# A change to a kernel

A Trainium2 kernel in Tile. Each change is traced through the code before it is run; then its result is given, and at the end why.

## The inputs

From the reference program:

~~~python
D_MODEL = 1024
BATCH = 1
SEQ = 128
DEPTH = 2
DEC_BATCH = 1
DEC_SEQ = 256
PAST_LEN = 128
GRID_W = 64
N_MIXERS = 2
N_S5_LAYERS = (DEPTH + 1) // 2
N_LRU_LAYERS = DEPTH // 2
S5_GROUP = 16
S5_GROUPS = D_MODEL // S5_GROUP
S5_STATE = 64
LRU_WIDTH = D_MODEL
LRU_BLOCKS = 16
LRU_BLOCK = LRU_WIDTH // LRU_BLOCKS
LRU_C = 8.0
CONV_W = 4
CONV_LEFT = 2
D_FF = 2816
ALPHA = (2.0 * DEPTH) ** 0.25
BETA = (8.0 * DEPTH) ** -0.25
LN_EPS = 1e-5
F32 = jnp.float32
kernel_name = "hybrid_s5_rglru_macaron_diffusion_step"
~~~

The reference program's inputs, by name, type and shape:

~~~text
x_prompt: float32 [1, 128, 1024]
x_sample: float32 [1, 256, 1024]
c: float32 [1, 1024]
state_s5: float32 [1, 1, 2, 2, 64, 64]
state_lru: float32 [1, 1, 2, 1024]
c_ctx: float32 [1024]
ada_w: float32 [2, 1024, 9216]
ada_b: float32 [2, 9216]
ln_g: float32 [2, 3, 1024]
ln_b: float32 [2, 3, 1024]
ffn_w_up: float32 [2, 2, 1024, 5632]
ffn_w_down: float32 [2, 2, 2816, 1024]
s5_w_in: float32 [1, 1024, 1024]
s5_a_re: float32 [1, 2, 64, 64]
s5_a_im: float32 [1, 2, 64, 64]
s5_log_dt: float32 [1, 2, 64]
s5_b_re: float32 [1, 64, 64, 16]
s5_b_im: float32 [1, 64, 64, 16]
s5_c_re: float32 [1, 64, 16, 64]
s5_c_im: float32 [1, 64, 16, 64]
s5_d: float32 [1, 1024]
s5_w_glu: float32 [1, 1024, 2048]
lru_w_in: float32 [1, 1024, 2048]
lru_conv_w: float32 [1, 4, 1024]
lru_conv_b: float32 [1, 1024]
lru_w_a: float32 [1, 2, 16, 64, 64]
lru_b_a: float32 [1, 2, 1024]
lru_w_x: float32 [1, 2, 16, 64, 64]
lru_b_x: float32 [1, 2, 1024]
lru_lambda: float32 [1, 2, 1024]
lru_w_out: float32 [1, 1024, 1024]
~~~

## The kernel

This version passes the check below. Parts that the changes do not touch are left out, as marked.

~~~python
from contextlib import ExitStack
import numpy as np
import concourse.bass as bass
from concourse import mybir
F32 = mybir.dt.float32
F32R = mybir.dt.float32r
I32 = mybir.dt.int32
ET = mybir.EngineType
AF = mybir.ActivationFunctionType
OP = mybir.AluOpType
PSUM = bass.MemoryType.PSUM
DRAM = bass.MemoryType.DRAM
D = 1024
NP, NS = 128, 256
N = NP + NS
KT = 8
FT = 22
ALPHA = 4.0 ** 0.25
EPS = 1e-5
Q = 8
NC_ = 49
ADA_BUFS = 3
NX = N + 4
CP = 64
LAG = 22
ADAS = 4, 2
COLS = ((0, NP, 0), (NP, N, 1))
def vw(t, off, dims, p0=0, np_=None):
    ps, n = t.ap[0]
    n = n if np_ is None else np_
    return bass.AP(t.tensor, t.offset + p0 * ps + off, [[ps, n]] + [list(d) for d in dims])
def backbone(ctx, tc, a, o):
    nc = tc.nc
    V, S, G, PE = nc.vector, nc.scalar, nc.gpsimd, nc.tensor
    def pool(name, bufs=1, **k):
        return ctx.enter_context(tc.tile_pool(name=name, bufs=bufs, **k))
    def phase(st, name, side="left"):
        return st.enter_context(tc.tile_pool(name=name, bufs=1, side=side, reuse_waits="tile"))
    const = pool("const")
# ... lines 40 to 45 left out
    scr = pool("scr", 2)
    sml = pool("sml", 2)
# ... lines 48 to 50 left out
    def psum():
        return mmp.tile([128, 512], F32, name="mm", tag="mm")
    def psaux():
        return aux.tile([128, 512], F32, name="aux", tag="aux")
    def wtile():
        return scr.tile([128, N], F32, name="w", tag="w", bufs=4)
    cond = const.tile([128, KT, 38], F32, name="cond")
    nc.sync.dma_start(cond, a["cond"])
    mod = {}
    for l in range(2):
        for s in range(3):
            mod[l, s] = const.tile([128, 3, KT, 2], F32, name=f"mod{l}{s}")
    def ada_chunks():
        for l in range(2):
            for s in range(3):
                shift_scale = [[(0, tp), (1, tp)] for tp in range(4)] if (l, s) == (0, 0) else \
                    [[(kind, tp) for tp in range(4)] for kind in (0, 1)]
                for group in shift_scale + [[(2, tp) for tp in range(4)]]:
                    for j in range(len(group)):
                        for kh in range(2):
                            yield l, s, group, j, kh
    ada_todo = list(ada_chunks())
    ada_loaded = []
    ada_done = set()
    ada_acc = [None, None, 0]
    ada_pend = []
    ada_extra = [None, 0, 0]
    def ada_room(pool, bufs):
        assert not any(x[2] for x in ada_loaded)
        ada_extra[:] = pool, bufs, 0
    def ada_load(cap=99, q=nc.gpsimd):
        while ada_todo and len(ada_loaded) < min(cap, ADA_BUFS + ada_extra[1]):
            extra = ada_extra[2] < ada_extra[1]
            pool = ada_extra[0] if extra else adp
            w = pool.tile([128, 4, 256], F32, name="adaw", tag="adaw", bufs=ada_extra[1] if extra else ADA_BUFS)
            ada_extra[2] += extra
            c = ada_todo.pop(0)
            l, s, group, j, kh = c
            kind, tp = group[j]
            q.dma_start(w, a["ada_w"][l, s, kind * 4 + tp, kh])
            ada_loaded.append((c, w, extra))
    def ada_fill(n=1, load=True, bank=psaux, flush=True):
        for _ in range(n):
            if not ada_loaded:
                return
            (l, s, group, j, kh), w, extra = ada_loaded.pop(0)
            ada_extra[2] -= extra
            if kh == 0:
                if flush:
                    ada_flush(bank)
                ada_acc[0] = bank()
            acc = ada_acc[0]
            for q in range(4):
                PE.matmul(acc[32 * q:32 * q + 32, :256], cond[:, kh * 4 + q, 6 - 2 * j:38 - 2 * j], w[:, q, :],
                          start=kh == 0, stop=kh == 1, tile_position=(0, 32 * q))
            if load:
                ada_load()
            if kh == 1:
                if j == 0:
                    ada_acc[1] = evp.tile([128, 256], F32, name="adae", tag="adae")
                    S.activation(ada_acc[1], acc[:, :256], AF.Copy)
                else:
                    V.tensor_tensor(ada_acc[1], ada_acc[1], acc[:, :256], op=OP.add)
                if j == len(group) - 1:
                    ada_pend.append((l, s, group, ada_acc[1]))
    def ada_flush(bank=psaux):
        while ada_pend:
            l, s, group, ev = ada_pend.pop(0)
            ps = bank()
            n = len(group)
            for c in range(2):
                PE.matmul(ps[:, 8 * c:8 * c + 8], ev[:, 128 * c:128 * c + 128], sel, start=True, stop=True)
            t = lambda k, tp: k * 8 + tp * 2
            t0, dt = t(*group[0]), t(*group[1]) - t(*group[0])
            V.tensor_tensor(vw(mod[l, s], 2 * t0, [[2, 2], [2 * dt, n], [1, 2]]), vw(ps, 0, [[8, 2], [2, n], [1, 2]]),
                            vw(ada_b, (l * 3 + s) * 24 + t0, [[1, 2], [dt, n], [0, 2]]), op=OP.add)
            ada_done.update((l, s, *x) for x in group)
    def ada_need(l, s, kinds=(0, 1, 2), tps=range(4)):
        while True:
            need = [x for x in ((l, s, k, t) for k in kinds for t in tps) if x not in ada_done]
            if not need:
                return
            if any((l, s, *x) in need for p in ada_pend for x in p[2] if p[:2] == (l, s)) or not ada_loaded:
                ada_flush()
            else:
                ada_fill(load=ada_extra[0] is None)
                if ada_extra[0] is not None:
                    ada_load(len(ada_loaded) + len(ada_todo) - 128, q=nc.sync)
    def load_const(name):
        t = const.tile(list(a[name].shape), F32, name="c_" + name)
        nc.sync.dma_start(t, a[name])
        return t
    fst = ExitStack()
    ada_room(phase(fst, "ada0"), 6)
    ada_load(4, nc.sync)
    sel = load_const("sel")
    ada_b = load_const("ada_b")
    S.activation(cond, cond, AF.Silu)
    r = act.tile([128, KT, N], F32, name="r")
    def load_x(*ks):
        for k in ks:
            nc.sync.dma_start(r[:, k, :], a["x"][k])
    load_x(0, 1)
    posr = load_const("posr")
    ones = const.tile([128, 128], F32, name="ones")
    G.memset(ones, 1.0)
    zero = const.tile([1, 32], F32R, name="zero")
    G.memset(zero.bitcast(F32), 0.0)
    omean = const.tile([128, 1], F32, name="omean")
    G.memset(omean, 1.0 / D)
    hh = act.tile([128, KT, 392], F32R, name="hh")
    hl = act.tile([128, KT, 392], F32R, name="hl")
    lag = const.tile([128, 6, KT], F32, name="lag")
    lab = const.tile([128, 6, KT], F32, name="lab")
    def fetched(src, n):
        raw = rawp.tile([128, 1024], F32, name="raw", tag="raw")
        nc.sync.dma_start(raw[:, :n], src)
        return raw
    def split_raw(raw, n, E=S):
        hi = hip.tile([128, 1024], F32R, name="hi", tag="hi")
        lo = lop.tile([128, 1024], F32R, name="lo", tag="lo")
        if E is S:
            S.activation(hi[:, :n], raw[:, :n], AF.Copy)
        else:
            E.tensor_copy(hi[:, :n], raw[:, :n])
        V.tensor_tensor(lo[:, :n], raw[:, :n], hi[:, :n], op=OP.subtract)
        return hi, lo
    def stream(src, n):
        return split_raw(fetched(src, n), n)
    def mm3(ps, w, c, xh, xl, start, stop):
        hi, lo = w
        PE.matmul(ps, hi[:, c:c + 128], xh, start=start, stop=False)
        PE.matmul(ps, hi[:, c:c + 128], xl, start=False, stop=False)
        PE.matmul(ps, lo[:, c:c + 128], xh, start=False, stop=stop)
    def load_pairs(srcs):
        return [[stream(src[:, kh * 1024:kh * 1024 + 1024], 1024) for src in srcs] for kh in range(2)]
    def pairs(w, n, xh, xl, at={}):
        ps = [(psum(), psum()) for _ in w[0]]
        for k in range(KT):
            if k in at:
                at[k]()
            for i, t in enumerate(w[k // 4]):
                for ag in range(2):
                    mm3(ps[i][ag][:, :n], t, k % 4 * 256 + ag * 128, xh[:, k, :n], xl[:, k, :n], k == 0, k == KT - 1)
        return ps
    def load_singles(srcs):
        return [stream(src, 1024) for src in srcs]
    def singles(w, n, xh, xl, at={}):
        ps = [psum() for _ in w]
        for k in range(KT):
            if k in at:
                at[k]()
            for i, t in enumerate(w):
                mm3(ps[i][:, :n], t, k * 128, xh[:, k, :n], xl[:, k, :n], k == 0, k == KT - 1)
        return ps
    def params(i, t0=0, t1=KT, out=None):
        m = mod[divmod(i, 3)]
        if out is None:
            out = (sml.tile([128, KT, 2], F32, name="gs", tag="gs"), sml.tile([128, KT, 2], F32, name="bs", tag="bs"))
# ... lines 210 to 219 left out
    def split_act(src, k, n):
        S.activation(hh[:, k, :n], src, AF.Copy)
        V.tensor_tensor(hl[:, k, :n], src, hh[:, k, :n], op=OP.subtract)
    def modulate(k, gs, bs):
        h = wtile()
        for c0, c1, g in COLS:
            S.activation(h[:, c0:c1], r[:, k, c0:c1], AF.Identity, bias=bs[:, k, g:g + 1], scale=gs[:, k, g:g + 1])
        split_act(h, k, N)
    class Norm:
        def __init__(self, i):
            self.i = i
            self.sums = (scr.tile([128, N], F32, name="sum1", tag="sum1", bufs=1),
                         scr.tile([128, N], F32, name="sum2", tag="sum2", bufs=1))
            self.st = ExitStack()
            if i < 5:
                ada_need(*divmod(i + 1, 3), kinds=(0, 1))
                self.gs, self.bs = params(i + 1)
                pp = phase(self.st, f"pre{i}", side="right")
                self.ph = pp.tile([128, KT, NX], F32R, name="ph")
                self.pl = pp.tile([128, KT, NX], F32R, name="pl")
# ... lines 240 to 243 left out
        def add(self, m):
# ... lines 245 to 248 left out
            else:
                sq = wtile()
                S.activation(sq, r[:, m, :], AF.Square)
                V.tensor_tensor(s1, s1, r[:, m, :], op=OP.add)
                V.tensor_tensor(s2, s2, sq, op=OP.add)
            if self.i < 5:
                w = wtile()
                for c0, c1, g in COLS:
                    V.tensor_scalar(w[:, c0:c1], r[:, m, c0:c1], self.gs[:, m, g:g + 1], None, op0=OP.mult)
                S.activation(self.ph[:, m, :N], w, AF.Copy)
                V.tensor_tensor(self.pl[:, m, :N], w, self.ph[:, m, :N], op=OP.subtract)
        def pre(self, load, group, srcs, n, then):
            w = [load(srcs[j:j + n]) for j in range(0, len(srcs), n)]
            ps = group(w[0], NX, self.ph, self.pl, {4: self.stats})
            for j, x in enumerate(w[1:]):
                ps = ps + group(x, NX, self.ph, self.pl, {} if j else {2: self.spread})
            nxt = load(then)
            self.rest()
            return ps, nxt
        def stats(self):
            st = psaux()
            for j in range(2):
                for c in range(3):
                    PE.matmul(st[:, j * 3 + c:j * 3 + c + 1], self.sums[j][:, 128 * c:128 * c + 128], omean,
                              start=True, stop=True)
            t = lambda n, w=3: sml.tile([128, w], F32, name=n, tag=n)
            mv, t3, y3, nv, nm = t("mv", 6), t("t3"), t("y3"), t("nv"), t("nm")
            V.tensor_copy(mv, st[:, 0:6])
            V.tensor_tensor(t3, mv[:, 0:3], mv[:, 0:3], op=OP.mult)
            V.tensor_tensor(t3, mv[:, 3:6], t3, op=OP.subtract)
            V.tensor_scalar(t3, t3, 0.0, EPS, op0=OP.max, op1=OP.add)
            V.tensor_scalar(nv, t3, -0.5, None, op0=OP.mult)
            V.tensor_scalar(t3.bitcast(I32), t3.bitcast(I32), 1, None, op0=OP.logical_shift_right)
            V.tensor_scalar(y3.bitcast(I32), t3.bitcast(I32), -1, 0x5F3759DF, op0=OP.mult, op1=OP.add)
            for _ in range(3):
                V.tensor_tensor(t3, y3, y3, op=OP.mult)
                V.tensor_tensor(t3, t3, nv, op=OP.mult)
                V.scalar_tensor_tensor(y3, t3, 1.5, y3, op0=OP.add, op1=OP.mult)
            V.scalar_tensor_tensor(nm, mv[:, 0:3], -1.0, y3, op0=OP.mult, op1=OP.mult)
            self.y3, self.nm = y3, nm
        def spread(self):
            y3, nm = self.y3, self.nm
            self.rs = scr.tile([128, N], F32, name="rs", tag="rs", bufs=1)
            self.ms = scr.tile([128, N], F32, name="ms", tag="ms", bufs=1)
            for j, (v, dst) in enumerate(((y3, self.rs), (nm, self.ms))):
                dg = wtile()
                for c in range(3):
                    V.tensor_scalar(dg[:, c * 128:c * 128 + 128], ident, v[:, c:c + 1], None, op0=OP.mult)
                ps = psaux()
                PE.matmul(ps[:, :N], ones, dg, start=True, stop=True)
                S.activation(dst, ps[:, :N], AF.Copy)
        def rest(self):
            i = self.i
            for k in range(KT):
                V.tensor_tensor(r[:, k, :], r[:, k, :], self.rs, op=OP.mult)
                V.tensor_tensor(r[:, k, :], r[:, k, :], self.ms, op=OP.add)
                modulate(k, self.gs, self.bs)
                G.tensor_scalar(r[:, k, :], r[:, k, :], lag[:, i, k:k + 1], lab[:, i, k:k + 1],
                                op0=OP.mult, op1=OP.add)
        def final(self):
            i = self.i
            for k in range(KT):
                E = G if k in (2, 5) else V
                E.tensor_tensor(r[:, k, :], r[:, k, :], self.rs, op=OP.mult)
                E.tensor_tensor(r[:, k, :], r[:, k, :], self.ms, op=OP.add)
                y = wtile()
                S.activation(y, r[:, k, :], AF.Identity, bias=ln_b[:, i, k:k + 1], scale=ln_g[:, i, k:k + 1])
                nc.sync.dma_start(o["y"][k], y)
        def apply(self, ps):
            gw = sml.tile([128, 4], F32, name="gw", tag="gw", bufs=4)
            V.tensor_copy(gw, ps[:, N:NX])
            t = wtile()
            V.tensor_tensor(t, ps[:, :N], self.rs, op=OP.mult)
            for c0, c1, g in COLS:
                V.scalar_tensor_tensor(t[:, c0:c1], self.ms[:, c0:c1], gw[:, g:g + 1], t[:, c0:c1],
                                       op0=OP.mult, op1=OP.add)
            return t, (gw[:, 2:3], gw[:, 3:4])
        def close(self):
            self.st.close()
    def ffn(i, splits, prev, side, before_last=None, first=None):
        l, s3 = divmod(i, 3)
        s = 0 if s3 == 0 else 1
        last = len(splits) - 1
        gate = sml.tile([128, KT, 2], F32, name="gate", tag="gate")
        nf0 = sum(splits[:1])
        zs = []
        def finish(z):
            zh = zp.tile([128, N], F32R, name="zh", tag="zh", bufs=max(splits))
            zl = zp.tile([128, N], F32R, name="zl", tag="zl", bufs=max(splits))
            S.activation(zh, z, AF.Copy)
            V.tensor_tensor(zl, z, zh, op=OP.subtract)
            zs.append((zh, zl))
        def evac(pa, pg):
            sl = scr.tile([128, N], F32, name="sl", tag="sl")
            z = wtile()
            S.activation(sl, pg[:, :N], AF.Silu)
            V.tensor_tensor(z, sl, pa[:, :N], op=OP.mult)
            finish(z)
        def evac_pre(pa, pg):
            sl = scr.tile([128, N], F32, name="sl", tag="sl")
            tg, bg = prev.apply(pg)
            ta, ba = prev.apply(pa)
            for c0, c1, g in COLS:
                S.activation(sl[:, c0:c1], tg[:, c0:c1], AF.Silu, bias=bg[g])
            for c0, c1, g in COLS:
                V.scalar_tensor_tensor(ta[:, c0:c1], ta[:, c0:c1], ba[g], sl[:, c0:c1], op0=OP.add, op1=OP.mult)
            finish(ta)
# ... lines 356 to 402 left out
    etd = dram.tile([16, 128, 1024], F32, name="etd")
    gd = dram.tile([16, 128, 1024], F32, name="gd")
    kd = dram.tile([2048, 240], F32, name="kd")
    td = dram.tile([128, 64, 128], F32, name="td")
    ud = dram.tile([KT, Q, 16, 8, NC_], F32, name="ud")
    yd = dram.tile([KT, Q, 16, 8, NC_], F32, name="yd")
    a8 = const.tile([128, 2, 2, 64], F32, name="a8")
    PI2 = (1.5703125, 4.837512969970703125e-4, 7.54978995489188e-8)
    MAGIC = 12582912.0
    def vexp(out, x, k, p):
        V.tensor_scalar(x, x, -87.0, 88.0, op0=OP.max, op1=OP.min)
        V.tensor_scalar(k, x, 1.4426950408889634, MAGIC, op0=OP.mult, op1=OP.add)
        V.tensor_scalar(k, k, MAGIC, None, op0=OP.subtract)
# ... lines 416 to 421 left out
        V.tensor_tensor(p, p, x, op=OP.mult)
        V.tensor_tensor(p, p, x, op=OP.mult)
        V.tensor_tensor(p, p, x, op=OP.add)
        V.tensor_scalar(p, p, 1.0, None, op0=OP.add)
        V.tensor_scalar(k, k, MAGIC + 127.0, None, op0=OP.add)
        V.tensor_scalar(k.bitcast(I32), k.bitcast(I32), 23, None, op0=OP.logical_shift_left)
        V.tensor_tensor(out, p, k, op=OP.mult)
    def s5_tables(gp_):
        par = gp_.tile([128, 192], F32, name="s5par")
        nc.sync.dma_start(par, a["s5a"])
        dsk = gp_.tile([128, 16], F32, name="s5dsk")
        nc.sync.dma_start(dsk, a["s5d"])
        mask = gp_.tile([128, 16], F32, name="s5mask")
        nc.sync.dma_start(mask, a["s5mask"])
        are, aim, ldt = par[:, 0:64], par[:, 64:128], par[:, 128:192]
        dt, mag, ang, kq, rr, z, sn, cs, t0, t1 = [gp_.tile([128, 64], F32, name=f"s5t{j}") for j in range(10)]
        vexp(dt, ldt, t0, t1)
        V.tensor_tensor(z, dt, are, op=OP.mult)
        vexp(mag, z, t0, t1)
        V.tensor_tensor(ang, dt, aim, op=OP.mult)
        yield
        V.tensor_scalar(t0, ang, 2.0 / np.pi, MAGIC, op0=OP.mult, op1=OP.add)
        V.tensor_scalar(kq, t0, MAGIC, None, op0=OP.subtract)
# ... lines 445 to 447 left out
        V.tensor_tensor(z, rr, rr, op=OP.mult)
        V.tensor_scalar(t0, z, -1.9515295891e-4, 8.3321608736e-3, op0=OP.mult, op1=OP.add)
        V.tensor_tensor(t0, t0, z, op=OP.mult)
        V.scalar_tensor_tensor(t0, t0, -1.6666654611e-1, z, op0=OP.add, op1=OP.mult)
        V.tensor_tensor(t0, t0, rr, op=OP.mult)
        V.tensor_tensor(sn, t0, rr, op=OP.add)
        V.tensor_scalar(t0, z, 2.443315711809948e-5, -1.388731625493765e-3, op0=OP.mult, op1=OP.add)
        V.tensor_tensor(t0, t0, z, op=OP.mult)
        V.scalar_tensor_tensor(t0, t0, 4.166664568298827e-2, z, op0=OP.add, op1=OP.mult)
        V.tensor_tensor(t0, t0, z, op=OP.mult)
        V.scalar_tensor_tensor(t0, z, -0.5, t0, op0=OP.mult, op1=OP.add)
        V.tensor_scalar(cs, t0, 1.0, None, op0=OP.add)
        V.tensor_scalar(t0, kq, 0.25, -0.375, op0=OP.mult, op1=OP.add)
        V.tensor_scalar(t0, t0, MAGIC, None, op0=OP.add)
        V.tensor_scalar(t0, t0, MAGIC, None, op0=OP.subtract)
        V.scalar_tensor_tensor(kq, t0, -4.0, kq, op0=OP.mult, op1=OP.add)
        V.tensor_scalar(t0, kq, 2.0, None, op0=OP.is_equal)
        V.tensor_scalar(t1, kq, 0.0, None, op0=OP.is_equal)
        V.tensor_tensor(t1, t1, t0, op=OP.subtract)
        V.tensor_scalar(t0, kq, 3.0, None, op0=OP.is_equal)
        V.tensor_scalar(ang, kq, 1.0, None, op0=OP.is_equal)
        V.tensor_tensor(ang, ang, t0, op=OP.subtract)
        V.tensor_tensor(rr, sn, t1, op=OP.mult)
        V.tensor_tensor(z, cs, ang, op=OP.mult)
        V.tensor_tensor(rr, rr, z, op=OP.add)
        V.tensor_tensor(z, cs, t1, op=OP.mult)
        V.tensor_tensor(t0, sn, ang, op=OP.mult)
        V.tensor_tensor(z, z, t0, op=OP.subtract)
        pw = gp_.tile([128, 2, 9, 64], F32, name="s5pw", tag="gch", bufs=2)
# ... lines 477 to 481 left out
        tp = gp_.tile([128, 2, 640], F32, name="s5tp")
        tq = gp_.tile([128, 640], F32, name="s5tq")
        def cmul(outr, outi, ar, ai, br, bi, dims):
            p = [vw(tp, j * 640, dims) for j in range(2)]
            V.tensor_tensor(p[0], ar, br, op=OP.mult)
            V.tensor_tensor(p[1], ai, bi, op=OP.mult)
            V.tensor_tensor(outr, p[0], p[1], op=OP.subtract)
            V.tensor_tensor(p[0], ar, bi, op=OP.mult)
            V.tensor_tensor(p[1], ai, br, op=OP.mult)
            V.tensor_tensor(outi, p[0], p[1], op=OP.add)
        for h in (1, 2, 4):
            P = lambda ri, e: vw(pw, ri * 576 + e * 64, [[64, h], [1, 64]])
            B = lambda ri: vw(pw, ri * 576 + h * 64, [[0, h], [1, 64]])
            cmul(P(0, h + 1), P(1, h + 1), P(0, 1), P(1, 1), B(0), B(1), [[64, h], [1, 64]])
        V.tensor_tensor(t0, are, are, op=OP.mult)
        V.tensor_tensor(t1, aim, aim, op=OP.mult)
        V.tensor_tensor(t0, t0, t1, op=OP.add)
# ... lines 499 to 501 left out
        V.tensor_tensor(t0, mag, are, op=OP.mult)
        V.tensor_tensor(t1, ang, aim, op=OP.mult)
        V.tensor_tensor(t0, t0, t1, op=OP.add)
        V.tensor_tensor(sn, t0, dt, op=OP.mult)
        V.tensor_tensor(t0, ang, are, op=OP.mult)
        V.tensor_tensor(t1, mag, aim, op=OP.mult)
        V.tensor_tensor(t0, t0, t1, op=OP.subtract)
        V.tensor_tensor(cs, t0, dt, op=OP.mult)
# ... lines 510 to 513 left out
        pe = gp_.tile([128, 2, 8, 64], F32, name="s5pe")
        pg = gp_.tile([128, 2, 10, 64], F32, name="s5pg")
# ... lines 516 to 523 left out
        def build_e(ch):
            g0 = ch * 4
            bc = gp_.tile([128, 4, 64], F32, name="s5bc", tag="bc", bufs=2)
            nc.sync.dma_start(bc, a["s5bc"][ch])
            ncr = gp_.tile([128, 64], F32, name="s5ncr", tag="ncr")
            V.tensor_scalar(ncr, bc[:, 2, :], -1.0, None, op0=OP.mult)
            bb = gp_.tile([128, 2, 80], F32, name="s5bb", tag="bb", bufs=2)
# ... lines 531 to 535 left out
            E = gp_.tile([128, 4, 2, 128], F32, name="s5E", tag="ech")
# ... lines 537 to 541 left out
        def build_g(ch, bc, ncr):
            g0 = ch * 4
            Gt = gp_.tile([128, 4, 2, 160], F32, name="s5G", tag="gch", bufs=2)
# ... lines 545 to 557 left out
        def store_e(ch, E):
            eo = gp_.tile([128, 1024], F32, name="s5eo", tag="eo")
            for j in range(2):
                pt = psum()
                for b in range(4):
                    PE.transpose(pt[:, b * 128:b * 128 + 128], E[:, j * 2 + b // 2, b % 2, :], ident)
                S.activation(eo[:, j * 512:j * 512 + 512], pt, AF.Copy)
                yield
            nc.gpsimd.dma_start(etd[ch], eo)
        def taps(ch, bb, Gt):
# ... lines 568 to 574 left out
            ks = gp_.tile([128, 240], F32, name="s5ks", tag="ks")
# ... lines 576 to 584 left out
        for ch in range(16):
# ... lines 586 to 592 left out
            cur = nxt
            yield
        for s in range(Q):
            nc.gpsimd.dma_start(td[16 * s:16 * s + 16],
                                kd.rearrange("(g j) c -> j g c", j=32)[0:16, :, (7 - s) * 16:(7 - s) * 16 + 128])
        yield
    gen = [None]
    def beside(slots, limit, soon=0):
        n = limit - 144 + len(ada_todo) + len(ada_loaded)
        c = [0, 0]
        def side():
            c[0] += 1
            if gen[0] is None and c[0] > slots:
                return
            if c[1] < n and (c[0] * n >= (c[1] + 1) * slots or c[1] < soon and c[0] % 2 == 0):
                c[1] += 1
                ada_fill()
            elif gen[0] is not None:
                with tc.high_priority(offset=-120):
                    next(gen[0], None)
        return side
    est = ExitStack()
    early = []
    def s5(i, prev):
        l, s3 = divmod(i, 3)
        with ExitStack() as st:
            sa = phase(st, "s5a")
            Ut = sa.tile([128, 64 * NC_ + 16], F32, name="s5U")
            G.memset(Ut[:, 64 * NC_:], 0.0)
            U = Ut[:, :64 * NC_].rearrange("p (g c) -> p g c", c=NC_)
            ucols = lambda g, w=CP: Ut[:, g * NC_:g * NC_ + w]
            def stage():
                return sa.tile([128, Q, NC_], F32, name="s5stg", tag="stg", bufs=3)
# ... lines 626 to 656 left out
            with ExitStack() as st2:
                sp = phase(st2, "s5b")
                init = sp.tile([128, 128], F32, name="s5init")
                nc.gpsimd.dma_start(init, a["s5s0"])
                sb = sp.tile([128, 50, 2, 64], F32, name="s5sb")
                G.memset(sb[:, 0], 0.0)
                def on_act(o, i):
                    S.activation(o, i, AF.Copy)
                def inputs(b):
                    if b < 4:
                        et = early[b]
                    else:
                        et = rawp.tile([128, 1024], F32, name="raw", tag="raw")
# ... lines 670 to 683 left out
                def steps(E, g0, n):
                    for k in range(32):
                        f0, ns = (k, 2) if k < 16 else (17 + k, 1)
                        av = lambda j: vw(a8, j * 128 + g0, [[0, ns], [64, 2], [1, n]])
                        sv = lambda o, d: vw(sb, f0 * 128 + g0 + o, [[17 * 128, ns], [d, 2], [1, n]])
                        new = wtile if E is V else (lambda: sp.tile([128, 4 * n], F32, name="s5p", tag="p", bufs=2))
                        p1, p2 = (vw(new(), 0, [[2 * n, ns], [n, 2], [1, n]]) for _ in range(2))
                        yield E.tensor_tensor(p1, av(0), sv(0, 64), op=OP.mult)
                        yield E.tensor_tensor(p2, av(1), sv(64, -64), op=OP.mult)
                        yield E.tensor_tensor(sv(128, 64), sv(128, 64), p1, op=OP.add)
                        yield E.tensor_tensor(sv(128, 64), sv(128, 64), p2, op=OP.add)
                al = {}
                def al_tiles():
                    for m in range(8):
                        p_, tag = ((hip, "hi"), (lop, "lo"))[m % 2]
                        al[m] = p_.tile([128, 1024], F32R, name="al", tag=tag).bitcast(F32)
                        G.memset(al[m][:, NC_ * 16:], 0.0)
                def align(copy, m, c0, n, s0, dr, d):
                    copy(vw(al[m], c0 * 16, [[16, n], [8, 2], [1, 8]], 64 * d, 64),
                         vw(sb, s0 * 128 + m * 8, [[128 * dr, n], [64, 2], [1, 8]], 64 * d, 64))
                def direct(m):
                    py = psum() if m < 6 else psaux()
                    tt = rawp.tile([128, 1024], F32, name="raw", tag="raw")
                    nc.sync.dma_start(tt.rearrange("p (g c) -> p g c", c=128), td[:, m * 8:m * 8 + 8, :])
                    PE.matmul(py, vw(zero, 0, [[0, 128]]), vw(zero, 0, [[0, 512]]), start=True, stop=False)
                    for g in range(8):
                        PE.matmul(py[:, g * CP:g * CP + CP], tt[:, g * 128:g * 128 + 128],
                                  ucols(m * 8 + g), start=False, stop=False)
                    return py
                def outputs(m, py):
                    gt = [rawp.tile([128, 1024], F32, name="raw", tag="raw") for _ in range(2)]
                    for j in range(2):
                        nc.sync.dma_start(gt[j], gd[m * 2 + j])
                    for g in range(8):
                        for ri in range(2):
                            c0 = ((g % 4) * 2 + ri) * 128
                            PE.matmul(py[:, g * CP:g * CP + CP], gt[g // 4][:, c0:c0 + 128],
                                      vw(al[m], ri * 8 + g, [[16, CP]]), start=False, stop=g == 7 and ri == 1)
                    Y = sp.tile([128, 8, NC_], F32, name="s5Y", tag="Y", bufs=3)
                    S.activation(Y, vw(py, 0, [[CP, 8], [1, NC_]]), AF.Gelu_apprx_tanh)
                    nc.scalar.dma_start(by_place(yd, m), Y.rearrange("p g c -> p (g c)"))
                def fetch(m):
                    yc = stage()
                    nc.gpsimd.dma_start(yc, by_channel(yd, m))
                    return yc.rearrange("p t c -> p (t c)")
# ... lines 729 to 732 left out
                        def first_part(m):
                            align(on_act, m, 0, 34, 0, 1, 0)
                            align(on_act, m, 0, 16, 15, -1, 1)
                        def second_part(m):
                            align(on_act, m, 34, 15, 34, 1, 0)
                            align(on_act, m, 16, 33, 49, -1, 1)
                        def split(m, e):
                            if e == 0:
                                S.activation(hh[:, m, :392], yc[m], AF.Copy)
                            else:
                                V.tensor_tensor(hl[:, m, :392], yc[m], hh[:, m, :392], op=OP.subtract)
# ... lines 744 to 784 left out
        with ExitStack() as st:
            sg_ = phase(st, "s5g")
            norm = None
            def evac(m, pa, pg):
                sg = sg_.tile([128, 392], F32, name="sg", tag="sg", bufs=2)
                S.activation(sg, pg[:, :392], AF.Sigmoid)
                V.tensor_tensor(sg, sg, pa[:, :392], op=OP.mult)
                for c0, cn, k0, g in ((0, 16, 0, 0), (128, 32, 17, 1)):
                    rv = vw(r, m * N + c0, [[Q, cn], [1, Q]])
                    V.scalar_tensor_tensor(rv, vw(sg, k0, [[1, cn], [NC_, Q]]), gate[:, m, g:g + 1], rv,
                                           op0=OP.mult, op1=OP.add)
            side = beside(8 + 4 * 2, 64)
            for m0, n, ks in ((0, 3, range(8)), (3, 1, (0, 2, 4, 6)), (4, 1, (0, 2, 4, 6)), (5, 1, ()), (6, 1, ()), (7, 1, ())):
                w = load_pairs([a["s5glu"][m0 + j] for j in range(n)])
                pss = pairs(w, 392, hh, hl, {k: side for k in ks})
                if m0 == 0:
                    ada_need(l, s3)
# ... lines 802 to 810 left out
    def lru_params():
        lp = phase(lst, "lrup", side="right")
        par = lp.tile([128, 4, 2, KT], F32, name="lpar")
        nc.sync.dma_start(par, a["lrupar"])
        cw = lp.tile([128, 5, KT], F32, name="lcw")
        nc.sync.dma_start(cw, a["lruconv"])
        lam = par[:, 0]
        t = [lp.tile([128, 2, KT], F32, name=f"lt{j}") for j in range(4)]
        s4, n8 = lp.tile([128, 2, KT], F32, name="ls4"), lp.tile([128, 2, KT], F32, name="ln8")
        V.tensor_scalar(t[0], lam, -1.0, None, op0=OP.mult)
        V.tensor_tensor(t[1], lam, t[0], op=OP.min)
        vexp(t[1], t[1], t[2], t[3])
        V.tensor_scalar(t[2], t[1], 2.0, None, op0=OP.add)
        V.reciprocal(t[2], t[2])
        V.tensor_tensor(t[1], t[1], t[2], op=OP.mult)
        V.tensor_tensor(t[2], t[1], t[1], op=OP.mult)
# ... lines 827 to 830 left out
        V.tensor_tensor(t[3], t[3], t[1], op=OP.mult)
        V.tensor_scalar(t[0], t[0], 0.0, None, op0=OP.max)
        V.scalar_tensor_tensor(t[0], t[3], 2.0, t[0], op0=OP.mult, op1=OP.add)
        V.tensor_scalar(s4, t[0], 4.0, None, op0=OP.mult)
        V.tensor_scalar(n8, t[0], -8.0, None, op0=OP.mult)
        lrp.update(par=par, cw=cw, s4=s4, n8=n8)
    def lru(i, prev):
        l, s3 = divmod(i, 3)
        st = ExitStack()
# ... lines 840 to 842 left out
        xc = la.tile([128, KT, N], F32, name="lxc")
        gt = la.tile([128, KT, N], F32, name="lgt")
        fin = la.tile([128, 2, KT], F32, name="lfin")
        lin = lambda m: a["lruin"][m // 2, :, (m % 2) * 1024:(m % 2) * 1024 + 1024]
        lout = lambda m: a["lruout"][m // 2, :, (m % 2) * 1024:(m % 2) * 1024 + 1024]
        def conv(m, t, b=None):
            if b is not None:
                for c0, c1, g in COLS:
                    S.activation(t[:, c0:c1], t[:, c0:c1], AF.Identity, bias=b[g])
            S.activation(xc[:, m], t[:, :N], AF.Identity, bias=cw[:, 4, m:m + 1], scale=cw[:, 2, m:m + 1])
        def taps(m, t):
            x = xc[:, m]
            for k in (0, 1, 3):
                for c0, c1, _ in COLS:
                    lo, hi = c0 + max(0, 2 - k), c1 - max(0, k - 2)
                    V.scalar_tensor_tensor(x[:, lo:hi], t[:, lo + k - 2:hi + k - 2], cw[:, k, m:m + 1], x[:, lo:hi],
                                           op0=OP.mult, op1=OP.add)
        R, GI, W, LW = {}, {}, {}, {}
        def gate_weights(m):
            LW[m] = rawp.tile([128, 2, 2, 2, 128], F32, name="raw", tag="raw")
            nc.sync.dma_start(LW[m], a["lruw"][m])
        def gates(mm):
            for d in range(2):
                R[mm, d] = lb.tile([128, N], F32, name="lR", tag="lR", bufs=11)
                GI[mm, d] = lb.tile([128, N], F32, name="lG", tag="lG", bufs=11)
                for ax, (dst, bias) in enumerate(((R[mm, d], ba), (GI[mm, d], bx))):
                    ps = psum()
                    PE.matmul(ps[:, :N], LW[mm // 2][:, mm % 2, d, ax, :], xc[:, mm], start=True, stop=True)
                    S.activation(dst, ps[:, :N], AF.Sigmoid, bias=bias[:, d, mm:mm + 1])
            for d in range(2):
                G.tensor_tensor(GI[mm, d], GI[mm, d], xc[:, mm], op=OP.mult)
        def decay(mm):
            for d in range(2):
                W[mm, d] = lb.tile([128, N], F32, name="lW", tag="lW", bufs=5) if d else xc[:, mm]
                A = R[mm, d]
                S.activation(W[mm, d], A, AF.Tanh, scale=s4[:, d, mm:mm + 1])
            for d in range(2):
                A = R[mm, d]
                S.activation(A, A, AF.Exp, scale=n8[:, d, mm:mm + 1])
        def root(mm):
            for d in range(2):
                S.activation(W[mm, d], W[mm, d], AF.Sqrt)
        def scan(mm, E=V):
# ... lines 886 to 900 left out
        def out_split(mm):
            split_act(gt[:, mm, :], mm, N)
        def gelu(m0, ps):
            for j, p in enumerate(ps):
                S.activation(gt[:, m0 - 8 + j, :], p[:, :N], AF.Gelu_apprx_tanh)
        def two(raws):
            return [split_raw(x, 1024, G) for x in raws]
        ps, w = prev.pre(load_singles, singles, [lin(j) for j in range(4)], 2, [lin(j) for j in range(4, 8)])
        raw = lambda m: fetched(lin(m) if m < 16 else lout(m - 16), 1024)
        prod = lambda w: singles(w, N, hh, hl)
        with tc.manual_schedule(engines={ET.DVE, ET.Activation}):
# ... lines 912 to 1003 left out
        norm = None
# ... lines 1005 to 1019 left out
    def gen_done():
        for _ in gen[0]:
            pass
        gen[0] = None
        gst.close()
        ep = phase(est, "s5e", side="right")
        for b in range(4):
            early.append(ep.tile([128, 1024], F32, name="s5e", tag="adaw", bufs=4))
            nc.sync.dma_start(early[b], etd[b])
        early.append(ep)
    out = [None]
    def enter(tp):
        ada_need(0, 0, (0, 1), (tp,))
        out[0] = params(0, 2 * tp, 2 * tp + 2, out[0])
        for k in (2 * tp, 2 * tp + 1):
            v = r[:, k, NP:N].rearrange("p (a b) -> p a b", b=64)
            pos = vw(posr, k * 4, [[1, 4], [0, 64]]) if k < 4 else vw(posc[0], (k - 4) * 64, [[0, 4], [1, 64]])
            V.tensor_tensor(v, v, pos, op=OP.add)
            modulate(k, *out[0])
            V.tensor_scalar(r[:, k, :], r[:, k, :], ALPHA, None, op0=OP.mult)
    def first(load):
        w = [load(0), None]
        load_x(2, 3)
        ada_load(8, nc.sync)
        at = {0: lambda: enter(0), 1: lambda: enter(1), 3: lambda: enter(2), 5: lambda: enter(3)}
        load_x(4, 5, 6, 7)
        posc.append(load_const("posc"))
        w[1] = load(1)
        for t, n in ((ident, "ident"), (ln_g, "ln_g"), (ln_b, "ln_b")):
            nc.sync.dma_start(t, a[n])
        ps = pairs(w, N, hh, hl, at)
        ada_room(None, 0)
        ada_load()
        fst.close()
        return ps
    posc = []
    ident = const.tile([128, 128], F32, name="c_ident")
    ln_g = const.tile([128, 6, KT], F32, name="c_ln_g")
    ln_b = const.tile([128, 6, KT], F32, name="c_ln_b")
    with tc.manual_schedule(engines={ET.PE}):
        gen[0] = s5_tables(phase(gst, "s5gen", side="right"))
        norm = ffn(0, (8, 7, 7), None, beside(125, 44, 9), gen_done, first)
        V.tensor_scalar(lag, ln_g, ALPHA, None, op0=OP.mult)
        V.tensor_scalar(lab, ln_b, ALPHA, None, op0=OP.mult)
        norm = s5(1, norm)
        norm = ffn(2, (11, 11), norm, beside(124, 92))
        norm = ffn(3, (11, 11), norm, beside(124, 126), lru_params)
        norm = lru(4, norm)
        norm = ffn(5, (11, 11), norm, beside(124, 144))
        norm.stats()
        norm.spread()
        norm.final()
def _layout(inp):
    f = lambda k: np.asarray(inp[k])
    A = {}
    x = np.concatenate([f("x_prompt")[0], f("x_sample")[0]], 0)
# ... lines 1076 to 1086 left out
    emb = lambda n: (lambda g: np.concatenate([np.sin(g), np.cos(g)], -1))(
        np.arange(n, dtype=np.float32)[:, None] * omega[None, :])
    A["posr"] = emb(NS // 64).T.reshape(4, 128, NS // 64).transpose(1, 0, 2)
    A["posc"] = emb(64).T.reshape(4, 128, 64).transpose(1, 0, 2)
    A["ada_b"] = f("ada_b").reshape(6, 24, 128).transpose(2, 0, 1)
    A["ln_g"] = f("ln_g").reshape(6, KT, 128).transpose(2, 0, 1)
    A["ln_b"] = f("ln_b").reshape(6, KT, 128).transpose(2, 0, 1)
    A["ada_w"] = f("ada_w").reshape(2, 2, 4, 128, 3, 12, 256).transpose(0, 4, 5, 1, 3, 2, 6)
    A["up"] = f("ffn_w_up").reshape(2, 2, KT, 128, 2, FT, 128).transpose(0, 1, 5, 3, 2, 4, 6).reshape(2, 2, FT, 128, 2048)
    A["down"] = f("ffn_w_down").reshape(2, 2, FT, 128, KT, 128).transpose(0, 1, 4, 3, 2, 5).reshape(2, 2, KT, 128, FT * 128)
    two = lambda w, n: w.reshape(KT, 128, n, 2, 128).transpose(2, 1, 3, 0, 4).reshape(n, 128, 2048)
    A["s5in"] = two(f("s5_w_in")[0].reshape(D, KT, 8, 16).swapaxes(2, 3), 4)
    A["s5glu"] = f("s5_w_glu")[0].reshape(KT, 8, 16, 2 * D).swapaxes(1, 2).reshape(KT, 128, 2, KT, 128).transpose(3, 1, 0, 2, 4).reshape(KT, 128, 2048)
    A["lruin"] = two(f("lru_w_in")[0], 8)
    A["lruout"] = two(f("lru_w_out")[0], 4)
# ... lines 1102 to 1126 left out
_OUTS = {"y": (KT, 128, N), "s5": (128, 2, 64), "lru": (128, 2, KT)}
def kernel(**inputs):
# ... lines 1129 to 1133 left out
    a = {k[3:]: nc.dram_tensor(k, v.shape, F32, kind="ExternalInput").ap() for k, v in arrays.items()}
    o = {k: nc.dram_tensor("out_" + k, s, F32, kind="ExternalOutput").ap() for k, s in _OUTS.items()}
# ... lines 1136 to 1146 left out
~~~

## The check

Each version is built for the chip and then run in the instruction-level simulator with its race detector on. The run must end, and the outputs must be finite and agree with the reference within bounds. A version can fail by a data race, a semaphore race, a deadlock, NaN or inf, wrong values, a read of memory that it has not written, or a refusal by the build. The simulator fills memory that was never written with NaN and refuses most reads of bytes that still belong to an earlier tile. Tile gives a tile its slot at its first write; tiles of one tag take their slots in the order in which the code first writes them, while other ready work may be reordered; a deadlock over slots is found when the kernel is built.

## Change 1, to the kernel above

~~~diff
--- before.py
+++ after.py
@@ -20,6 +20,7 @@
 Q = 8
 NC_ = 49
 ADA_BUFS = 3
+ADA_VEC = [(0, 2, 2)] + [(1, s, kind) for s in range(3) for kind in range(3) if s < 2 or kind == 2]
 NX = N + 4
 CP = 64
 LAG = 22
@@ -63,18 +64,23 @@
     def ada_chunks():
         for l in range(2):
             for s in range(3):
-                shift_scale = [[(0, tp), (1, tp)] for tp in range(4)] if (l, s) == (0, 0) else \
+                groups = [[(0, tp), (1, tp)] for tp in range(4)] if (l, s) == (0, 0) else \
                     [[(kind, tp) for tp in range(4)] for kind in (0, 1)]
-                for group in shift_scale + [[(2, tp) for tp in range(4)]]:
+                for group in groups + [[(2, tp) for tp in range(4)]]:
+                    if (l, s, group[0][0]) in ADA_VEC:
+                        vec_todo.extend((l, s, group[0][0], t) for t in range(KT))
+                        continue
                     for j in range(len(group)):
                         for kh in range(2):
                             yield l, s, group, j, kh
+    vec_todo = []
     ada_todo = list(ada_chunks())
     ada_loaded = []
     ada_done = set()
     ada_acc = [None, None, 0]
     ada_pend = []
     ada_extra = [None, 0, 0]
+    vec = [None] * 4
     def ada_room(pool, bufs):
         assert not any(x[2] for x in ada_loaded)
         ada_extra[:] = pool, bufs, 0
@@ -113,6 +119,32 @@
                     V.tensor_tensor(ada_acc[1], ada_acc[1], acc[:, :256], op=OP.add)
                 if j == len(group) - 1:
                     ada_pend.append((l, s, group, ada_acc[1]))
+    def vec_pool():
+        st = ExitStack()
+        vec[3] = vp = phase(st, "vec")
+        vec[:2] = vp.tile([128, 2, D], F32, name="cb"), vp.tile([128, 256], mybir.dt.bfloat16, name="dump")
+        nc.sync.dma_start(vec[0], bass.AP(a["condr"].tensor, 0, [[0, 128], [1, 2 * D]]))
+        S.activation(vec[0], vec[0], AF.Silu)
+        return st
+    def ada_vec():
+        if not vec_todo:
+            return
+        l, s, kind, t = vec_todo.pop(0)
+        cb, dump = vec[:2]
+        w = fetched(a["ada_t"][ADA_VEC.index((l, s, kind)), t], 1024)
+        if t == 0:
+            vec[2] = vec[3].tile([128, KT, 2, 4], F32, name="part", tag="part")
+        part = vec[2]
+        for q in range(4):
+            wq = w[:, q * 256:q * 256 + 256]
+            for g, out in enumerate((dump, wq)):
+                V.scalar_tensor_tensor(out, wq, 1.0, cb[:, g, q * 256:q * 256 + 256], op0=OP.mult, op1=OP.mult,
+                                       accum_out=part[:, t, g, q:q + 1])
+        if t == KT - 1:
+            m = mod[l, s][:, kind]
+            V.reduce_sum(m, part, axis=mybir.AxisListType.X)
+            V.tensor_tensor(m, m, vw(ada_b, (l * 3 + s) * 24 + kind * KT, [[1, KT], [0, 2]]), op=OP.add)
+            ada_done.update((l, s, kind, tp) for tp in range(4))
     def ada_flush(bank=psaux):
         while ada_pend:
             l, s, group, ev = ada_pend.pop(0)
@@ -130,12 +162,14 @@
             need = [x for x in ((l, s, k, t) for k in kinds for t in tps) if x not in ada_done]
             if not need:
                 return
-            if any((l, s, *x) in need for p in ada_pend for x in p[2] if p[:2] == (l, s)) or not ada_loaded:
+            if need[0][:3] in ADA_VEC:
+                ada_vec()
+            elif any((l, s, *x) in need for p in ada_pend for x in p[2] if p[:2] == (l, s)) or not ada_loaded:
                 ada_flush()
             else:
                 ada_fill(load=ada_extra[0] is None)
                 if ada_extra[0] is not None:
-                    ada_load(len(ada_loaded) + len(ada_todo) - 128, q=nc.sync)
+                    ada_load(len(ada_loaded) + len(ada_todo) - 64, q=nc.sync)
     def load_const(name):
         t = const.tile(list(a[name].shape), F32, name="c_" + name)
         nc.sync.dma_start(t, a[name])
@@ -152,8 +186,6 @@
             nc.sync.dma_start(r[:, k, :], a["x"][k])
     load_x(0, 1)
     posr = load_const("posr")
-    ones = const.tile([128, 128], F32, name="ones")
-    G.memset(ones, 1.0)
     zero = const.tile([1, 32], F32R, name="zero")
     G.memset(zero.bitcast(F32), 0.0)
     omean = const.tile([128, 1], F32, name="omean")
@@ -230,6 +262,7 @@
             self.i = i
             self.sums = (scr.tile([128, N], F32, name="sum1", tag="sum1", bufs=1),
                          scr.tile([128, N], F32, name="sum2", tag="sum2", bufs=1))
+            self.last = []
             self.st = ExitStack()
             if i < 5:
                 ada_need(*divmod(i + 1, 3), kinds=(0, 1))
@@ -249,6 +282,9 @@
             else:
                 sq = wtile()
                 S.activation(sq, r[:, m, :], AF.Square)
+                if self.i == 5 and m == KT - 1:
+                    self.last = [(r[:, m, :], sq)]
+                    return
                 V.tensor_tensor(s1, s1, r[:, m, :], op=OP.add)
                 V.tensor_tensor(s2, s2, sq, op=OP.add)
             if self.i < 5:
@@ -267,35 +303,43 @@
             return ps, nxt
         def stats(self):
             st = psaux()
-            for j in range(2):
-                for c in range(3):
-                    PE.matmul(st[:, j * 3 + c:j * 3 + c + 1], self.sums[j][:, 128 * c:128 * c + 128], omean,
-                              start=True, stop=True)
+            terms = [self.sums, *self.last]
+            PE.matmul(st[:, 0:6], vw(zero, 0, [[0, 128]]), zero[:, 0:6], start=True, stop=False)
+            for e, t in enumerate(terms):
+                for j in range(2):
+                    for c in range(3):
+                        PE.matmul(st[:, j * 3 + c:j * 3 + c + 1], t[j][:, 128 * c:128 * c + 128], omean,
+                                  start=False, stop=e == len(terms) - 1 and (j, c) == (1, 2))
             t = lambda n, w=3: sml.tile([128, w], F32, name=n, tag=n)
-            mv, t3, y3, nv, nm = t("mv", 6), t("t3"), t("y3"), t("nv"), t("nm")
-            V.tensor_copy(mv, st[:, 0:6])
-            V.tensor_tensor(t3, mv[:, 0:3], mv[:, 0:3], op=OP.mult)
-            V.tensor_tensor(t3, mv[:, 3:6], t3, op=OP.subtract)
-            V.tensor_scalar(t3, t3, 0.0, EPS, op0=OP.max, op1=OP.add)
-            V.tensor_scalar(nv, t3, -0.5, None, op0=OP.mult)
-            V.tensor_scalar(t3.bitcast(I32), t3.bitcast(I32), 1, None, op0=OP.logical_shift_right)
-            V.tensor_scalar(y3.bitcast(I32), t3.bitcast(I32), -1, 0x5F3759DF, op0=OP.mult, op1=OP.add)
+            mv, t3, nv, yn = t("mv", 6), t("t3"), t("nv"), t("yn", 6)
+            y3, nm = yn[:, 0:3], yn[:, 3:6]
+            E = V if self.i == 5 else G
+            S.activation(mv, st[:, 0:6], AF.Copy)
+            E.tensor_tensor(t3, mv[:, 0:3], mv[:, 0:3], op=OP.mult)
+            E.tensor_tensor(t3, mv[:, 3:6], t3, op=OP.subtract)
+            E.tensor_scalar(t3, t3, 0.0, EPS, op0=OP.max, op1=OP.add)
+            E.tensor_scalar(nv, t3, -0.5, None, op0=OP.mult)
+            E.tensor_scalar(y3.bitcast(I32), t3.bitcast(I32), -0.5, float(0x5F3759DF), op0=OP.mult, op1=OP.add)
             for _ in range(3):
-                V.tensor_tensor(t3, y3, y3, op=OP.mult)
-                V.tensor_tensor(t3, t3, nv, op=OP.mult)
-                V.scalar_tensor_tensor(y3, t3, 1.5, y3, op0=OP.add, op1=OP.mult)
-            V.scalar_tensor_tensor(nm, mv[:, 0:3], -1.0, y3, op0=OP.mult, op1=OP.mult)
-            self.y3, self.nm = y3, nm
+                E.tensor_tensor(t3, y3, y3, op=OP.mult)
+                E.tensor_tensor(t3, t3, nv, op=OP.mult)
+                E.tensor_scalar(t3, t3, 1.5, None, op0=OP.add)
+                E.tensor_tensor(y3, t3, y3, op=OP.mult)
+            E.tensor_scalar(nm, mv[:, 0:3], -1.0, None, op0=OP.mult)
+            E.tensor_tensor(nm, nm, y3, op=OP.mult)
+            hi, lo = (sml.tile([128, 6], F32R, name=n, tag=n) for n in ("sthi", "stlo"))
+            E.tensor_copy(hi, yn)
+            E.tensor_tensor(lo, yn, hi, op=OP.subtract)
+            self.stat = hi, lo
         def spread(self):
-            y3, nm = self.y3, self.nm
             self.rs = scr.tile([128, N], F32, name="rs", tag="rs", bufs=1)
             self.ms = scr.tile([128, N], F32, name="ms", tag="ms", bufs=1)
-            for j, (v, dst) in enumerate(((y3, self.rs), (nm, self.ms))):
-                dg = wtile()
+            for j, dst in enumerate((self.rs, self.ms)):
+                ps = psaux()
                 for c in range(3):
-                    V.tensor_scalar(dg[:, c * 128:c * 128 + 128], ident, v[:, c:c + 1], None, op0=OP.mult)
-                ps = psaux()
-                PE.matmul(ps[:, :N], ones, dg, start=True, stop=True)
+                    for e, v in enumerate(self.stat):
+                        PE.matmul(ps[:, c * 128:c * 128 + 128], vw(v, 3 * j + c, [[0, 128]]), identr,
+                                  start=e == 0, stop=e == 1)
                 S.activation(dst, ps[:, :N], AF.Copy)
         def rest(self):
             i = self.i
@@ -307,13 +351,19 @@
                                 op0=OP.mult, op1=OP.add)
         def final(self):
             i = self.i
-            for k in range(KT):
-                E = G if k in (2, 5) else V
-                E.tensor_tensor(r[:, k, :], r[:, k, :], self.rs, op=OP.mult)
-                E.tensor_tensor(r[:, k, :], r[:, k, :], self.ms, op=OP.add)
-                y = wtile()
-                S.activation(y, r[:, k, :], AF.Identity, bias=ln_b[:, i, k:k + 1], scale=ln_g[:, i, k:k + 1])
-                nc.sync.dma_start(o["y"][k], y)
+            on = {k: G if k in (2, 5) else V for k in range(KT)}
+            scale = lambda k: on[k].tensor_tensor(r[:, k, :], r[:, k, :], self.rs, op=OP.mult)
+            with tc.manual_schedule(engines={ET.DVE, ET.Activation, ET.Pool}):
+                scale(0)
+                scale(2)
+                scale(1)
+                for k in (0, 1, 3, 2, 4, 6, 5, 7):
+                    if k > 2:
+                        scale(k)
+                    on[k].tensor_tensor(r[:, k, :], r[:, k, :], self.ms, op=OP.add)
+                    S.activation(r[:, k, :], r[:, k, :], AF.Identity, bias=ln_b[:, i, k:k + 1],
+                                 scale=ln_g[:, i, k:k + 1])
+                    nc.sync.dma_start(o["y"][k], r[:, k, :])
         def apply(self, ps):
             gw = sml.tile([128, 4], F32, name="gw", tag="gw", bufs=4)
             V.tensor_copy(gw, ps[:, N:NX])
@@ -597,16 +647,16 @@
                                 kd.rearrange("(g j) c -> j g c", j=32)[0:16, :, (7 - s) * 16:(7 - s) * 16 + 128])
         yield
     gen = [None]
-    def beside(slots, limit, soon=0):
-        n = limit - 144 + len(ada_todo) + len(ada_loaded)
+    def beside(slots, n, soon=0, nvec=0):
         c = [0, 0]
+        n += nvec
         def side():
             c[0] += 1
             if gen[0] is None and c[0] > slots:
                 return
             if c[1] < n and (c[0] * n >= (c[1] + 1) * slots or c[1] < soon and c[0] % 2 == 0):
                 c[1] += 1
-                ada_fill()
+                (ada_vec if c[1] <= nvec else ada_fill)()
             elif gen[0] is not None:
                 with tc.high_priority(offset=-120):
                     next(gen[0], None)
@@ -793,7 +843,7 @@
                     rv = vw(r, m * N + c0, [[Q, cn], [1, Q]])
                     V.scalar_tensor_tensor(rv, vw(sg, k0, [[1, cn], [NC_, Q]]), gate[:, m, g:g + 1], rv,
                                            op0=OP.mult, op1=OP.add)
-            side = beside(8 + 4 * 2, 64)
+            side = beside(8 + 4 * 2, 0)
             for m0, n, ks in ((0, 3, range(8)), (3, 1, (0, 2, 4, 6)), (4, 1, (0, 2, 4, 6)), (5, 1, ()), (6, 1, ()), (7, 1, ())):
                 w = load_pairs([a["s5glu"][m0 + j] for j in range(n)])
                 pss = pairs(w, 392, hh, hl, {k: side for k in ks})
@@ -1045,27 +1095,32 @@
         load_x(4, 5, 6, 7)
         posc.append(load_const("posc"))
         w[1] = load(1)
-        for t, n in ((ident, "ident"), (ln_g, "ln_g"), (ln_b, "ln_b")):
+        eye = scr.tile([128, N], F32, name="eye", tag="rs", bufs=1)[:, :128]
+        for t, n in ((eye, "ident"), (ln_g, "ln_g"), (ln_b, "ln_b")):
             nc.sync.dma_start(t, a[n])
+        G.tensor_copy(identr, eye)
         ps = pairs(w, N, hh, hl, at)
         ada_room(None, 0)
         ada_load()
         fst.close()
         return ps
     posc = []
-    ident = const.tile([128, 128], F32, name="c_ident")
+    identr = const.tile([128, 128], F32R, name="ident")
+    ident = identr.bitcast(F32)
     ln_g = const.tile([128, 6, KT], F32, name="c_ln_g")
     ln_b = const.tile([128, 6, KT], F32, name="c_ln_b")
     with tc.manual_schedule(engines={ET.PE}):
         gen[0] = s5_tables(phase(gst, "s5gen", side="right"))
-        norm = ffn(0, (8, 7, 7), None, beside(125, 44, 9), gen_done, first)
+        norm = ffn(0, (8, 7, 7), None, beside(125, 42, 9), gen_done, first)
         V.tensor_scalar(lag, ln_g, ALPHA, None, op0=OP.mult)
         V.tensor_scalar(lab, ln_b, ALPHA, None, op0=OP.mult)
         norm = s5(1, norm)
-        norm = ffn(2, (11, 11), norm, beside(124, 92))
-        norm = ffn(3, (11, 11), norm, beside(124, 126), lru_params)
+        with vec_pool():
+            norm = ffn(2, (11, 11), norm, beside(124, 0, 0, 28))
+            norm = ffn(3, (11, 11), norm, beside(124, 6, 0, len(vec_todo) - KT), lru_params)
         norm = lru(4, norm)
-        norm = ffn(5, (11, 11), norm, beside(124, 144))
+        with vec_pool():
+            norm = ffn(5, (11, 11), norm, beside(30, 0, 0, KT))
         norm.stats()
         norm.spread()
         norm.final()
@@ -1091,6 +1146,9 @@
     A["ada_b"] = f("ada_b").reshape(6, 24, 128).transpose(2, 0, 1)
     A["ln_g"] = f("ln_g").reshape(6, KT, 128).transpose(2, 0, 1)
     A["ln_b"] = f("ln_b").reshape(6, KT, 128).transpose(2, 0, 1)
+    A["condr"] = np.stack([f("c_ctx"), f("c")[0]]).reshape(1, 2 * D)
+    A["ada_t"] = np.stack([f("ada_w")[l, :, (s * 3 + kind) * D:(s * 3 + kind + 1) * D].T.reshape(KT, 128, 1024)
+                           for l, s, kind in ADA_VEC])
     A["ada_w"] = f("ada_w").reshape(2, 2, 4, 128, 3, 12, 256).transpose(0, 4, 5, 1, 3, 2, 6)
     A["up"] = f("ffn_w_up").reshape(2, 2, KT, 128, 2, FT, 128).transpose(0, 1, 5, 3, 2, 4, 6).reshape(2, 2, FT, 128, 2048)
     A["down"] = f("ffn_w_down").reshape(2, 2, FT, 128, KT, 128).transpose(0, 1, 4, 3, 2, 5).reshape(2, 2, KT, 128, FT * 128)
~~~

### Trace

1. Hunks in order.
 - `ADA_VEC`: 8 triples.
 - `ada_chunks`: skips those groups and fills `vec_todo`.
 - `vec_pool`, `ada_vec`: left pool "vec" (`cb`, `dump`, `part`), tag "raw", DRAM `condr`, `ada_t`.
 - `ada_need`: vec branch; constant 128 becomes 64.
 - `ones` removed.
 - `Norm.add`: norm 5 keeps its last tile out of the sums.
 - `stats`: one zero-opened PSUM group, chain on GpSimd or VectorE, hi/lo F32R result.
 - `spread`: broadcast-stationary matmuls against `identr`.
 - `final`: in place on `r`, manual order on three engines.
 - `beside`: counts instead of limits.
 - `first`: `eye` in tag "rs", copied to `identr`.
 - Main sequence: two `vec_pool` scopes.
 - `_layout`: `condr`, `ada_t`.

2. Chunk counts. The old total is 24 per (l, s), so 144. Eight groups of 8 leave, so 80 remain and `vec_todo` holds 64. `vec_todo = []` precedes `list(ada_chunks())`, so the generator's free name is bound. The head cap was 144-128 = 16 chunks; now 80-64 = 16. The first 16 chunks are still (0,0) kinds 0 and 1, which `enter` needs.

3. Does each consumer find its work done?
 - Vec order: (0,2,2) 0-7, (1,0,0) 8-15, (1,0,1) 16-23, (1,0,2) 24-31, (1,1,0) 32-39, (1,1,1) 40-47, (1,1,2) 48-55, (1,2,2) 56-63.
 - `ffn(2)` asks for 28 vec steps. Norm(2) needs steps through 23.
 - `ffn(3)` evaluates `len(vec_todo) - KT` after `ffn(2)`, where `ada_need` runs 2 steps beyond the 28: 34-8 = 26, ending at 55, then 6 chunk fills. Norm(3) needs steps through 47; the lru gate needs 55.
 - The chunks for (1,2,0) and (1,2,1) number 16; 6 are filled in `ffn(3)` and the other 10 in `lru(4)`.
 - `ffn(5)` has 8 left, all (1,2,2).

4. Could a vec step run outside its pool? After `ffn(3)`, `vec[2]` and `cb` belong to a closed pool. That would need fewer than about 101 `side` calls in `ffn(3)`: step 26 of 32 is reached when `c*32 >= 26*124`, so c = 101. Conversely, (1,2,2) could begin early if `ada_need` for Norm(3) ran before c = 70, where 18 steps are done. The call sites are in the left-out part of `ffn`. The printed slots value is 124 in both versions and no visible line contradicts it.

5. `part` lifetime. `if t == 0:` allocates and t = 7 reduces. (1,0,2) spans steps 24-31, so t = 0..5 fall in `ffn(2)` and t = 6, 7 in `ffn(3)`. One `vec_pool` covers both, so the tile stays live. Each of the 8x2x4 slots is written once by `accum_out` before `reduce_sum` reads it. The output view is [128,8,2], the reduced shape of [128,8,2,4].

6. `ada_vec` operands. For g=0 the product goes to bf16 `dump`; for g=1 it overwrites `wq`, after g=0 has read it. Input and output coincide exactly and `in1` is another tensor, so VectorE streams elementwise in place. The accumulator destination is F32, so the sum is not kept in bf16. All inputs start at partition 0, so the Trainium skill's hazard on its VectorE page, two SBUF inputs starting in different quadrants, does not arise.

7. `cb` load. The source pattern is [[0,128],[1,2048]], the destination [128,2,1024]. Element counts agree (2048 per partition) and both are contiguous per partition; ranks differ. Does the builder demand equal ranks? No printed line decides; the other printed DMAs have matching shapes where both sides can be seen. This remains a risk of a build refusal, without evidence for it. A zero-step source is a broadcast, and the Trainium skill's DMA page says a source may repeat.

8. `ada_t` layout. Columns `(s*3+kind)*D` match the old reshape `(…,3,12,256)`, with kind*4 blocks of 256. After `.T`, row t*128+p is the output column and the free axis the input row. `ada_b` is read at `(l*3+s)*24 + kind*8 + t`, the same column. In `cb`, g=0 is `c_ctx` and g=1 is `c`; `COLS` gives the prompt g=0. The `cond` layout is in the left-out part of `_layout`.

9. "raw" slots. A vec step's `w` is freed by 8 VectorE operations that wait only on its DMA, `cb`, and older `part` or `dump` uses. None waits for a later PE matmul, so the manual PE order cannot close a ring through it. The pool adds 8192+512+256 bytes in ffn scopes, where the much larger s5 and lru pools are closed. Its own closing leaves norm and `lrup` on the right side.

10. `stats` in PSUM. The opener has `start=True` over columns 0:6 across 128 output partitions. The Trainium skill's PSUM page says such a matmul clears the bank's bits and sets those of the columns written. All later matmuls have `start=False`, so they add to zero. With norm 5 there are 2 terms, 12 matmuls; stop falls on the last one. `zero` was memset at the start and the opener's K=1 operands are both F32R.

11. Norm 5's last tile. `add` returns before adding m=7 to the sums; `stats` adds `r[:, 7, :]` and `sq` as another term. `sq` holds one of four "w" slots until the stats matmuls, which come directly after `ffn(5)`. `final` no longer takes "w". The mean weight 1/D applies to both terms equally.

12. Seed arithmetic. The shift is replaced by `-0.5` on int32 bits, computed in fp32. Rounding near 1e9 is tens of units of the bit pattern, about 1e-5 relative in the seed. Three Newton trips take 3.4% to below fp32 rounding. The split `t3+1.5`, then times `y3`, repeats the old formula. `mv` is moved by ScalarE, so GpSimd reads only SBUF.

13. `spread`. Output[m,n] = sum over k of v[k]·I[k,n] = v[n], with hi then lo. Each of three column blocks begins with `start=True`, clearing bits for the bank, but the previous block is already complete and its data stays. For j=0 columns 0-2 are `y3`; for j=1 columns 3-5 are `nm`. The dtypes are F32R on both sides, each written by an engine into an F32R tile.

14. Identity. `eye` is loaded and copied to `identr` in `first`, before `pairs`. `ident` is its F32 view for the transposes. The generator starts at a `side` call; `first` makes none. The "rs" slot is released after the copy, long before the first `spread`. No printed line still uses `ones`.

15. `final` order. V: scale 0, scale 1, add 0, add 1, 3, 4, 6, 7. Pool: scale 2, add 2, scale 5, add 5. ScalarE: 0,1,3,2,4,6,5,7. Every ScalarE entry follows the add of its own k, and no V or Pool entry waits on ScalarE within the block, so no cycle exists. Each DMA reads `r[:, k, :]` after its activation, and nothing writes it later.

16. Weighing. No certain fault was found. Residual risks are the `cb` DMA's rank difference (build), the reduction of `accum_out`, and the hidden slot count of step 4. The riskiest new access is the `part` and `cb` use across scopes; `len(vec_todo) - KT` closes it by leaving exactly (1,2,2) for the second pool. The forecast is a pass.

Verdict before the run: it passes the check (chance of passing: 69 in 100).

### Result

The version passed the check.

## Why change 1 passed

A near version was refused by the build:

~~~text
AssertionError: TensorScalarPtr output 0 (dump_6551): the access pattern [[2, 128], [0, 256]] ([step, count] pairs, steps in elements) names some elements more than once. No semaphore wait can go between two writes of one instruction, and bass does not define which of them stays (an accumulating DMA loses additions). Name each element once, or split the instruction into several, each waiting for the one before to complete.
  line 218, in pairs: at[k]()
  line 652, in side: ada_fill()
  line 108, in ada_fill: ada_vec(l, s, group, j, w)
  line 137, in ada_vec: V.scalar_tensor_tensor(vw(dump, q % 2, [[0, 256]]), w[:, q, :], 1.0, cb[:, g, q * 256:q * 256 + 256], op0=OP.mult, op1=OP.mult,
~~~

From that version to this one (the hunks that bear on the fault; 11 others are left out):

~~~diff
--- before.py
+++ after.py
@@ -128,19 +120,30 @@
                 if j == len(group) - 1:
                     ada_pend.append((l, s, group, ada_acc[1]))
-    def ada_vec(l, s, group, t, w):
+    def vec_pool():
+        st = ExitStack()
+        vec[3] = vp = phase(st, "vec")
+        vec[:2] = vp.tile([128, 2, D], F32, name="cb"), vp.tile([128, 256], mybir.dt.bfloat16, name="dump")
+        nc.sync.dma_start(vec[0], bass.AP(a["condr"].tensor, 0, [[0, 128], [1, 2 * D]]))
+        S.activation(vec[0], vec[0], AF.Silu)
+        return st
+    def ada_vec():
+        if not vec_todo:
+            return
+        l, s, kind, t = vec_todo.pop(0)
         cb, dump = vec[:2]
+        w = fetched(a["ada_t"][ADA_VEC.index((l, s, kind)), t], 1024)
         if t == 0:
             vec[2] = vec[3].tile([128, KT, 2, 4], F32, name="part", tag="part")
         part = vec[2]
-        for g in range(2):
-            for q in range(4):
-                V.scalar_tensor_tensor(vw(dump, q % 2, [[0, 256]]), w[:, q, :], 1.0, cb[:, g, q * 256:q * 256 + 256], op0=OP.mult, op1=OP.mult,
+        for q in range(4):
+            wq = w[:, q * 256:q * 256 + 256]
+            for g, out in enumerate((dump, wq)):
+                V.scalar_tensor_tensor(out, wq, 1.0, cb[:, g, q * 256:q * 256 + 256], op0=OP.mult, op1=OP.mult,
                                        accum_out=part[:, t, g, q:q + 1])
         if t == KT - 1:
-            kind = group[0][0]
             m = mod[l, s][:, kind]
             V.reduce_sum(m, part, axis=mybir.AxisListType.X)
             V.tensor_tensor(m, m, vw(ada_b, (l * 3 + s) * 24 + kind * KT, [[1, KT], [0, 2]]), op=OP.add)
-            ada_done.update((l, s, *x) for x in group)
+            ada_done.update((l, s, kind, tp) for tp in range(4))
     def ada_flush(bank=psaux):
         while ada_pend:
@@ -1109,13 +1116,10 @@
         V.tensor_scalar(lab, ln_b, ALPHA, None, op0=OP.mult)
         norm = s5(1, norm)
-        with ExitStack() as vst:
-            vec[3] = vp = phase(vst, "vec")
-            vec[:2] = vp.tile([128, 2, D], F32, name="cb"), vp.tile([128, 2], F32, name="dump")
-            nc.sync.dma_start(vec[0], bass.AP(a["condr"].tensor, 0, [[0, 128], [1, 2 * D]]))
-            S.activation(vec[0], vec[0], AF.Silu)
-            norm = ffn(2, (11, 11), norm, beside(124, 92))
-            norm = ffn(3, (11, 11), norm, beside(124, 126), lru_params)
+        with vec_pool():
+            norm = ffn(2, (11, 11), norm, beside(124, 0, 0, 28))
+            norm = ffn(3, (11, 11), norm, beside(124, 6, 0, len(vec_todo) - KT), lru_params)
         norm = lru(4, norm)
-        norm = ffn(5, (11, 11), norm, beside(30, 144))
+        with vec_pool():
+            norm = ffn(5, (11, 11), norm, beside(30, 0, 0, KT))
         norm.stats()
         norm.spread()
~~~

The likeliest place to break is the product that `V.scalar_tensor_tensor` must write although only `accum_out` is wanted. The near version put it in `dump`, a `[128, 2]` F32 tile, through `vw(dump, q % 2, [[0, 256]])`, so 256 writes in each partition named one element. The message prints that pattern as `[[2, 128], [0, 256]]` and refuses it: each element may be named once, since no semaphore wait fits between two writes of one instruction. That rule comes from the message. The Trainium skill's DMA page gives a like rule for one DMA.

Here `for g, out in enumerate((dump, wq))` supplies real room. `dump` is `vp.tile([128, 256], mybir.dt.bfloat16, name="dump")`, 256 distinct elements per partition. `wq` is a 256-element slice of `w`, overwritten at g=1, its last use. The accumulator columns `part[:, t, g, q:q + 1]` are 8 x 2 x 4 = 64, each written once before `V.reduce_sum`.

The near version stopped at its first build error, so its other lines were not run. The chip was not run either.

The trace in hindsight. Step 6 decided most: it follows `dump` and `wq` as outputs and the F32 accumulator, but never asks whether an output names an element twice, the question on which the near version failed. The recounts hold: 80 chunks, 64 vec steps, and 30 then 26 then 8 of them; c = 101 and c = 70 in step 4; 8192+512+256 bytes in step 9. The result settles the `cb` DMA's differing ranks (step 7) and the accumulator reduction, as far as the build and simulator go. Step 4 rested on the left-out part of `ffn`, step 8 partly on `_layout`, and step 9 assumed that larger pools elsewhere leave room.

To carry over. When a Vector instruction is kept only for its `accum_out`, check that its main output's access pattern names each element once. A zero-step dump is refused by the build, while a full-width scratch tile or an exact in-place output was accepted here.
